# A change to a kernel

A Trainium2 kernel in raw Bass. Each change is traced through the code before it is run; then its result is given, and at the end why.

## The inputs

From the reference program:

~~~python
D_MODEL = 1024
BATCH = 1
SEQ = 256
DEPTH = 2
HEAD_DIM = 64
ROPE_DIM = HEAD_DIM // 4
ROPE_THETA = 500000.0
NORM_EPS = 1e-6
Q_BLOCK = 128
SCALE = HEAD_DIM ** -0.5
NEG = -1e30
FORCE = 1e9
NSA_HEADS = 5
CMP_BLOCK = 32
CMP_STRIDE = 16
CMP_HIDDEN = 128
SLC_BLOCK = 64
SLC_TOPN = 16
WIN = 512
DSA_HEADS = 5
IDX_HEADS = 8
IDX_DIM = 32
IDX_ROPE_DIM = IDX_DIM // 4
DSA_TOPK_MAX = 256
DIL_PAIRS = ((128, 1), (512, 4), (2048, 16))
DIL_HEADS_PER_GROUP = 2
DIL_HEADS = len(DIL_PAIRS) * DIL_HEADS_PER_GROUP
DIL_KEYS = DIL_PAIRS[0][0] // DIL_PAIRS[0][1] + 1
D_MIX = (NSA_HEADS + DSA_HEADS + DIL_HEADS) * HEAD_DIM
D_FF = 2816
CONV_WIDTH = 3
IN_SPLITS = (
    NSA_HEADS * HEAD_DIM,
    HEAD_DIM, HEAD_DIM,
    HEAD_DIM, HEAD_DIM,
    HEAD_DIM, HEAD_DIM,
    3 * NSA_HEADS,
    DSA_HEADS * HEAD_DIM, HEAD_DIM, HEAD_DIM,
    IDX_HEADS * IDX_DIM, IDX_DIM, IDX_HEADS,
    DIL_HEADS * HEAD_DIM, DIL_HEADS * HEAD_DIM, DIL_HEADS * HEAD_DIM,
)
DEPTH_2 = 1
def setup_inputs(seed=0):
    out = dict(first_inputs(seed))
    for name, value in second_inputs(seed + 1).items():
        if name != "x":
            out[name + "_2"] = value
    return out
def setup_inputs(seed=0):
    import zlib
    import numpy as np
    out = dict(_drawn_inputs(seed))
    spreads = {}
    factors = {'cmp_pos': 4.847,
     'conv_b': 3.905,
     'lru_b_a_2': 64.0,
     'lru_b_x_2': 52.181,
     'hgrn_norm_2': 3.982,
     'lru_conv_b_2': 4.097}
    for name, (base, spread) in spreads.items():
        noise = np.random.default_rng([zlib.crc32(name.encode()), seed]).standard_normal(out[name].shape)
        drawn = base * np.exp(spread * noise) if base else spread * noise
        out[name] = jnp.asarray(drawn.astype(out[name].dtype))
    for name, factor in factors.items():
        out[name] = (out[name] * factor).astype(out[name].dtype)
    return out
~~~

## The kernel

This version passes the check below. Parts that the changes do not touch are left out, as marked.

~~~python
from contextlib import ExitStack
from itertools import zip_longest
import numpy as np
import concourse.bass as bass
from concourse import mybir
F32 = mybir.dt.float32
F32R = mybir.dt.float32r
BF16 = mybir.dt.bfloat16
ALU = mybir.AluOpType
ACT = mybir.ActivationFunctionType
AX = mybir.AxisListType
D = 1024
# ... lines 13 to 84 left out
        self.owner.prev = (self.sem, self.n)
# ... lines 86 to 95 left out
        self.e, self.counting, self.seen, self.prev = e, counting, {}, None
    def wait_ge(self, sem, value):
        if self.seen.get(sem.name, 0) < value:
            self.e.wait_ge(sem, value)
            self.seen[sem.name] = value
# ... lines 101 to 105 left out
def program(nc, wst, prm, msk, prm2, gains, lvl, x, out):
    ctx = ExitStack()
    with ctx:
# ... lines 109 to 113 left out
        tile_at = {entry[1:5]: m for m, entry in enumerate(plan)}
# ... lines 115 to 133 left out
        sm = sb("sm", [128, 1152])
# ... lines 135 to 143 left out
        PB = [ctx.enter_context(nc.psum_tensor(f"pb{i}", [128, 512], F32)) for i in range(8)]
# ... lines 145 to 147 left out
        def par2(name):
            a, w = at2[name]
            return PQ[:, a:a + w]
# ... lines 151 to 168 left out
        def halves(bank):
            return PB[bank][:, :].rearrange("p (f q) -> p f q", f=2)
# ... lines 171 to 174 left out
        lam6 = [take(2) for _ in range(5)]
# ... lines 176 to 198 left out
        M = space(2048).rearrange("p (e q) -> p e q", e=8)
# ... lines 200 to 208 left out
        xc, T_r, T_i, aa = XN2
        xp, s2, s4 = (M[:, 2 * i:2 * i + 2, :] for i in range(3))
        pr, cv = M[:, 6:8, :], lf
# ... lines 212 to 261 left out
        def proj(l, b, t):
            if t and b not in (2, 3):
                return proj1[l, b]
            return proj0[l, b, t]
# ... lines 266 to 274 left out
        def full(slot, c, scale=1.0):
# ... lines 276 to 343 left out
            m = tile_at[l, "down", 10, 0]
# ... lines 345 to 359 left out
        def tensor_program(e):
            q = TQ
            free = [None] * 8
            def bank_free(b):
                if free[b] is not None:
                    q.wait_ge(*free[b])
# ... lines 366 to 388 left out
            def tokens_half(m, t, bank, k0, first, last, ready, high_first=None, between=None,
# ... lines 390 to 410 left out
                mm.then_inc(*(used(m) if t else half_used(m)))
# ... lines 412 to 414 left out
            def features(m, bank, j, k0, k1, ready):
# ... lines 416 to 426 left out
                if k1 == 8:
                    mm.then_inc(*(used(m) if j else half_used(m)))
# ... lines 429 to 444 left out
            def wide_features(m, bank, j, k0, k1, ready):
# ... lines 446 to 456 left out
                if k1 == 8:
# ... lines 458 to 460 left out
                    mm.then_inc(*(used(m) if j else half_used(m)))
# ... lines 462 to 464 left out
            def down(m, j, last):
# ... lines 466 to 471 left out
                for t in range(2):
# ... lines 473 to 481 left out
                    mm.then_inc(*(used(m) if t else half_used(m)))
            def down_quarter(l, t, n):
                m = tile_at[l, "down", 10, 0]
# ... lines 485 to 492 left out
                mm.then_inc(*(used(m) if t and n else half_used(m, t, n)))
# ... lines 494 to 503 left out
            def layer(l):
# ... lines 505 to 508 left out
                def project(b, k, banks):
                    by_tokens(tile_at[l, "in", b, k], banks, 4 * k, k == 0, k == 1, n1)
                    if k:
                        free[banks[0]], free[banks[1]] = proj(l, b, 0), proj(l, b, 1)
                def evicted(b):
                    q.wait_ge(*proj(l, b, 0))
                    q.wait_ge(*proj(l, b, 1))
                def transposed(first, last):
                    for n in range(first, last + 1):
                        b = PAIRB[n]
                        bank_free(b)
# ... lines 520 to 523 left out
                        free[b] = qk(l, n)
                def indexer(t):
# ... lines 526 to 528 left out
                    for h in range(4):
                        bank_free(4 + h)
# ... lines 531 to 536 left out
                    for h in range(4):
                        free[4 + h] = relu[l, t, h]
                def compress():
                    q.wait_ge(*pos_done[l])
                    q.wait_ge(*zeroed["PT"])
                    bank_free(4)
# ... lines 543 to 585 left out
                for j in range(11):
                    if j:
                        wide(tile_at[l, "up", j, 0], (0, 1), n2)
                        wide(tile_at[l, "up", 11 + j, 0], (2, 3), n2)
                        down(tile_at[l, "down", j - 1, 0], j - 1, False)
                    free[0], free[1], free[2], free[3] = (ff_sum[l, j, i] for i in range(4))
# ... lines 592 to 596 left out
            def attention(l, transposed, evicted):
                n1 = [hl_done[("n1", l), k] for k in range(8)]
                mix = [mix_hl[l, k // 2] for k in range(8)]
                def part(b, k, t):
                    tokens_half(tile_at[l, "in", b, k], t, 6 + t, 4 * k, k == 0, k == 1, n1)
                    if k:
                        free[6 + t] = proj(l, b, t)
# ... lines 604 to 623 left out
                def scores(p):
                    js = halves_of(p)
                    q.wait_ge(s_msk, 16)
                    for j in js:
# ... lines 628 to 634 left out
                        bank_free(j % 2)
# ... lines 636 to 644 left out
                    for j in js:
                        free[j % 2] = exped[l, j]
                def turned(p):
                    for j in halves_of(p):
                        b, n = 2 + j % 2, len(segments(j)) * (jobs[j][1] + 1) * 128
                        q.wait_ge(*normed[l, j])
                        bank_free(b)
# ... lines 652 to 654 left out
                        free[b] = pt_done(j)[l, j]
# ... lines 656 to 669 left out
                def values(p, *banks):
# ... lines 671 to 673 left out
                    for b in banks:
                        bank_free(b)
# ... lines 676 to 688 left out
                def keys_and_values():
# ... lines 690 to 694 left out
                    free[4] = cmp_v[l, "vbd"]
                def compressed_scores():
# ... lines 697 to 699 left out
                    bank_free(5)
# ... lines 701 to 705 left out
                    free[5] = cmp_v[l, "scores"]
                def compressed_turned():
                    q.wait_ge(*cmp_v[l, "softmax"])
                    bank_free(5)
# ... lines 710 to 712 left out
                    free[5] = ce_turned[l]
                def last_values():
# ... lines 715 to 717 left out
                    bank_free(7)
# ... lines 719 to 724 left out
                    mm.then_inc(*used(m))
                def last_values_turned():
# ... lines 727 to 731 left out
                    free[7] = dve[l, "last values"]
# ... lines 733 to 777 left out
                free[4], free[5] = mix_hl[l, 0], mix_hl[l, 1]
# ... lines 779 to 792 left out
                free[4], free[5], free[6], free[7] = (mix_hl[l, b] for b in range(4))
# ... lines 794 to 798 left out
                for b, bank in OUTB.items():
                    free[bank] = x_new[("out", l), b[0], b[1]]
                turn_half(("n2", l), 1, 0)
            def second_block():
# ... lines 803 to 808 left out
                for h in range(2):
                    for i in range(2):
                        free[TURNB["mp"][h][i]] = dve["scaled", 2 * h + i]
# ... lines 812 to 814 left out
                free[4], free[5] = dve["tokens", 0], dve["tokens", 1]
# ... lines 816 to 818 left out
                free[6] = dve["log f"]
                q.wait_ge(s_prm2, 16)
                def proj(j, bank, drained):
                    by_features(tile_at[2, "in", j, 0], bank, mp)
                    free[bank] = drained
                def products(i):
# ... lines 825 to 827 left out
                    for f in range(2):
                        b = 4 + 2 * (i % 2) + f
                        bank_free(b)
# ... lines 831 to 835 left out
                        free[b] = picked[i, f]
                def chunks_between():
                    q.wait_ge(*level_w["between"])
                    for f in range(2):
                        bank_free(4 + f)
                        e.matmul(PB[4 + f][:, 0:256].rearrange("p (h q) -> p h q", h=2), W[1][:, f, 0:128],
                                 Z[0][:, :, f, 128:256], start=True, stop=True).then_inc(*mm_small("between", f))
                        free[4 + f] = act["between", f]
                def scan_values():
                    for t in range(2):
# ... lines 846 to 848 left out
                        bank_free(4 + t)
# ... lines 850 to 856 left out
                        mm.then_inc(*mm_small("scan", t))
                        free[4 + t] = dve["scan out", t]
                def scan_turned():
                    q.wait_ge(*dve["scan gated"])
                    bank_free(6)
# ... lines 862 to 866 left out
                    mm.then_inc(*mm_small("scan turned"))
                    free[6] = gl_done["y", 3]
                deep = [lambda: products(0), lambda: products(1), lambda: products(2), lambda: products(3),
                        lambda: products(4), lambda: products(5), lambda: products(6), lambda: products(7),
                        chunks_between, scan_values, None, scan_turned]
# ... lines 872 to 878 stand in the diff
                    bank_free(6 + i)
                    for f in range(2):
# ... lines 881 to 896 stand in the diff
                    free[b] = gated[n, qq]
                def branch(n, half):
                    m = tile_at[2, "branch", BRANCHES[n], half]
# ... lines 900 to 902 left out
                    for e2 in (2 * half, 2 * half + 1):
                        b = branch_bank(n, e2)
                        bank_free(b)
# ... lines 906 to 912 left out
                        mm.then_inc(*(used(m) if e2 % 2 else half_used(m, e2)))
                        free[b] = b_used[n, e2]
                for n in range(4):
# ... lines 916 to 921 stand in the diff
                                    step()
                        branch(n, half)
                merged = [b_used["merged", k // 2] for k in range(8)]
# ... lines 925 to 928 left out
                for (t, n), b in DOWNB.items():
                    free[b] = b_used["post1", t, n]
# ... lines 931 to 936 left out
                for j in range(16):
                    b = 2 * (j % 2)
                    wide(tile_at[2, "up", j, 0], (b, b + 1), lp)
                    free[b], free[b + 1] = ff_sum[2, j, 0], ff_sum[2, j, 1]
                    if j:
                        down(tile_at[2, "down", j - 1, 0], j - 1, False)
                down(tile_at[2, "down", 15, 0], 15, True)
# ... lines 944 to 946 left out
        def scalar_program(e):
            q = SQ
            def split(m):
# ... lines 950 to 953 left out
                if slot_before(m) is not None:
                    q.wait_ge(*used[slot_before(m)])
                e.activation(whi[:, split_slot(m), 0:w], raw[:, m % RAW, 0:w], ACT.Copy).then_inc(*hi(m))
            def ahead(*tile):
                split(two_on(*tile))
            def square_half(n, h):
                ss = norm_of[n][:, 0:4]
                for t in range(2):
                    q.wait_ge(*stream_ready(n, t, h))
                    e.activation(squared(n, t, h), X[:, t, 512 * h:512 * h + 512], ACT.Square,
                                 scale=1.0 / 32, accum_out=ss[:, 2 * t + h:2 * t + h + 1]).then_inc(*squares(n, t, h))
            def high_half(n, h, gain):
                q.wait_ge(s_prm, 16)
                for b in (2 * h, 2 * h + 1):
                    q.wait_ge(*turned[n, b])
                    for i in range(2):
                        k = 2 * b + i
                        a = e.activation(hh[:, k, :], PB[TURNB[n[0]][h][b % 2]][:, i * L:i * L + L], ACT.Copy,
                                         scale=gain[:, k:k + 1])
                    a.then_inc(*hh_done(n, b))
            def diagonal(n):
                for t in range(2):
                    q.wait_ge(*powed[n, t])
                    e.activation(PT[:, 0, 128 * t:128 * t + 128], ident, ACT.Copy,
                                 scale=norm_of[n][:, 6 + t:7 + t]).then_inc(*diag(n, t))
            def layer(l):
                def project(b, t, bank):
                    c0, w = BLOCKS[b]
                    q.wait_ge(*(used if t else half_used)[tile_at[l, "in", b, 1]])
                    q.wait_ge(*powed[("n1", l), t])
                    e.activation(P[:, t, c0:c0 + w], PB[bank][:, 0:w], ACT.Copy,
                                 scale=norm_of["n1", l][:, 6 + t:7 + t]).then_inc(*proj0(l, b, t))
                def transposed(n):
                    b = PAIRB[n]
                    q.wait_ge(*mm_qk[l, n])
                    for i, (c, w, scale, copies) in enumerate(turn_pairs[n]):
                        for slot, r0, r1, rows in copies:
                            a = e.activation(QT[r1:r1 + rows, slot, :], PB[b][r0:r0 + rows, i * L:i * L + L], ACT.Copy,
                                             scale=scale)
                    a.then_inc(*qk_a(l, n))
                def indexer(t):
                    n = 128 * (t + 1)
                    q.wait_ge(*mm_idx[l, t])
                    for h in range(4):
# ... lines 998 to 1001 left out
                        e.activation(rl[:, h % 2, 0:2 * n], PB[4 + h][:, 0:2 * n], ACT.Relu,
                                     scale=0.0625).then_inc(*relu(l, t, h))
                if l == 0:
                    q.wait_ge(*landed(0))
                    for c in range(0, CH, 1024):
                        e.activation(whi[:, 0, c:c + 1024], raw[:, 0, c:c + 1024],
                                     ACT.Copy).then_inc(*(hi(0) if c else hi("first")))
                    high_half(("n1", 0), 0, par("n10"))
                    split(1)
                else:
                    ahead(0, "down", 10, 0)
# ... lines 1013 to 1019 left out
                for t in range(2):
                    q.wait_ge(*proj(l, 0, t))
                e.activation(gs, P[:, :, C_G:C_G + 15], ACT.Exp, scale=-1.0).then_inc(*gate_exp(l))
# ... lines 1023 to 1044 left out
                if l == 0:
                    e.activation(lam6[0], par("lam"), ACT.Abs).then_inc(*act())
                    q.wait_ge(*q.prev)
                    e.activation(lam6[1], lam6[0], ACT.Exp, scale=-1.0).then_inc(*act("lam"))
                for j in range(11):
                    ahead(l, "up", j, 0)
                    for i in range(2):
                        q.wait_ge(*(used if i else half_used)[tile_at[l, "up", j, 0]])
                        if j:
                            q.wait_ge(*ff_conv[l, j - 1])
                        e.activation(ua[:, i, :], PB[i][:, L:2 * L], ACT.Copy).then_inc(*ff_low(l, j, i))
                    ahead(l, "up", 11 + j, 0)
                    if j:
                        q.wait_ge(*gl_done[tile_at[l, "down", j - 1, 0]])
                    q.wait_ge(*ff_sum[l, j, "scaled"])
                    for i in range(2):
                        f = 2 * j + i
                        e.activation(cc[:, i, :], ua[:, i, :], ACT.Identity, scale=cw[:, 3 * f + 2:3 * f + 3],
                                     bias=cbp[:, f:f + 1]).then_inc(*ff_cc(l, j, i))
                    if j:
                        q.wait_ge(*ff_glu[l, j - 1])
# ... lines 1066 to 1072 stand in the diff
                    q.wait_ge(*ff_glu[l, j])
# ... lines 1074 to 1079 stand in the diff
                        k, t, hs = jobs[j]
                        b, n = j % 2, 128 * (t + 1)
                        q.wait_ge(*maxed[l, j])
# ... lines 1083 to 1093 left out
                def turned(p):
                    for j in halves_of(p):
# ... lines 1096 to 1101 left out
                        e.activation(turned_at(j)[:, 0:n], PB[2 + j % 2][:, 0:n], ACT.Copy).then_inc(*pt_a(l, j))
                def shares():
                    for i in range(2):
                        s = segment(DI, i, 1)[0]
                        q.wait_ge(*dve[l, i, "least"])
                        e.activation(f6[:, 3 * i:3 * i + 3], nm[:, s:s + 3], ACT.Exp, scale=-1.0,
                                     bias=z4[:, i:i + 1]).then_inc(*act(l, i, "share"))
                def mixed(b):
                    q.wait_ge(*mm_val[l, 5 if b < 2 else LAST])
                    e.activation(hh[:, 2 * b:2 * b + 2, :], PB[4 + b][:, :].rearrange("p (k q) -> p k q", k=2),
                                 ACT.Copy).then_inc(*mix_hh(l, b))
                ahead(l, "in", 2, 0)
                q.wait_ge(*cmp_v[l, "gelu in"])
                e.activation(h3, h2, ACT.Tanh, scale=float(np.sqrt(2.0 / np.pi))).then_inc(*tanh_h(l))
# ... lines 1116 to 1126 left out
                e.activation(QT[0:80, CT, :], PB[5][0:80, 0:256], ACT.Copy).then_inc(*ce_turned(l))
# ... lines 1128 to 1140 left out
                q.wait_ge(*used[tile_at[l, "in", 5, 0]])
                q.wait_ge(*scored[l, 0, 3])
                e.activation(rl[0:64, 0, 0:256], PB[7][0:64, 0:256], ACT.Copy).then_inc(*last_v(l))
# ... lines 1144 to 1159 left out
            def post_square(n, t, c, done):
                q.wait_ge(*done(t, c))
                e.activation(E[:, 2 * t + c, :], PB[DOWNB[t, c]][:, :], ACT.Square, scale=1.0 / 32,
                             accum_out=norm_of[n][:, 2 * t + c:2 * t + c + 1]).then_inc(*squares(n, t, c))
            def keep_y(n, src):
                if n >= 2:
                    q.wait_ge(*used[tile_at[2, "branch", BRANCHES[n - 2], 1]])
                e.activation(gh[:, n % 2, :, :], src, ACT.Copy).then_inc(*gh_done("y", n))
            def second_block():
                n, gain = ("mp", 2), par("gf")
                ahead(1, "down", 10, 0)
# ... lines 1171 to 1177 left out
                for b in range(4):
                    q.wait_ge(*dve["scaled", b])
                    q.wait_ge(*used[tile_at[2, "tok", 0, b // 2]])
                    e.activation(hh[:, 2 * b:2 * b + 2, :], scaled[:, 2 * b:2 * b + 2, :], ACT.Copy).then_inc(*hh_done("in", b))
                ahead(2, "in", 4, 0)
                for t in range(2):
                    q.wait_ge(*used[tile_at[2, "tok", 0, 1]])
                    e.activation(vt[:, t, :], PB[4 + t][:, 0:256], ACT.Copy, scale=norm_of[n][:, 6 + t:7 + t])
                    q.wait_ge(*dve["half scales"])
                    e.activation(g1[:, t, :], PB[4 + t][:, 256:512], ACT.Tanh,
                                 scale=norm_of[n][:, t:t + 1]).then_inc(*act("tokens", t))
                def scan_branch():
                    ab, l1 = dd
                    q.wait_ge(*used[tile_at[2, "in", 4, 0]])
                    e.activation(ab, halves(6), ACT.Abs).then_inc(*act())
                    q.wait_ge(*q.prev)
                    e.activation(l1, ab, ACT.Exp, scale=-1.0).then_inc(*act())
                    q.wait_ge(*q.prev)
                    e.activation(ab, l1, ACT.Ln, bias=1.0).then_inc(*act("log"))
                    q.wait_ge(*dve["log f"])
                    e.activation(l1, lf, ACT.Exp).then_inc(*act("f"))
                    yield
                    q.wait_ge(*used[tile_at[2, "in", 3, 0]])
                    e.activation(qs, halves(7), ACT.Copy).then_inc(*act("q"))
# ... lines 1202 to 1213 left out
                    for f in range(2):
                        q.wait_ge(*mm_small["between", f])
                        e.activation(sc[:, f, :], PB[4 + f][:, 0:256], ACT.Copy).then_inc(*act("between", f))
                    yield
                    for t in range(2):
                        q.wait_ge(*mm_small["scan", t])
                        q.wait_ge(*b_used[1, 3, "sum"])
                        e.activation(dd[0][:, t, :], PB[4 + t][:, 0:256], ACT.Square).then_inc(*act("scan square", t))
                    yield
                    yield
                    q.wait_ge(*mm_small["scan turned"])
                    keep_y(3, halves(6))
                    yield
                deep = scan_branch()
                next(deep)
# ... lines 1229 to 1235 stand in the diff
                for f in range(2):
# ... lines 1237 to 1248 stand in the diff
                    for f in range(2):
# ... lines 1250 to 1281 stand in the diff
                        for qq in gates_of(n == 0, half):
                            ahead(2, "gate", k, qq)
                            q.wait_ge(*used[tile_at[2, "gate", k, qq]])
                            if n >= 2:
# ... lines 1286 to 1293 stand in the diff
                        ahead(2, "branch", k, half)
                        if n == 1 and half:
                            q.wait_ge(*dve["lru out"])
                            keep_y(2, th[:, :, :])
                        for e2 in (2 * half, 2 * half + 1) if n == 3 else ():
                            q.wait_ge(*b_used[n, e2, "sum"])
                            if half:
                                q.wait_ge(*used[tile_at[2, "gate", k, 3]])
                            e.activation(merged_at(e2)[0], M[:, 2 * e2:2 * e2 + 2, :], ACT.Copy,
                                         scale=0.5).then_inc(*hh_done("merged", e2))
# ... lines 1304 to 1306 left out
                summed_by = lambda t, n: (used if t else half_used)[tile_at[2, "out", n, 1]]
# ... lines 1308 to 1313 left out
                high_half(n, 0, par2("lp"))
                high_half(n, 1, par2("lp"))
                square_half(n, 0)
                square_half(n, 1)
                for j in range(16):
# ... lines 1319 to 1321 left out
                    if j >= 2:
                        q.wait_ge(*used[tile_at[2, "down", j - 2, 0]])
                    e.activation(gh[:, j % 2, :, :], z, ACT.Copy).then_inc(*gh_done(tile_at[2, "down", j, 0]))
                    if j:
                        ahead(2, "down", j - 1, 0)
                ahead(2, "down", 15, 0)
                for t in range(2):
                    for c in range(2):
                        post_square("post2", t, c, lambda t, n: (used if t else half_used)[tile_at[2, "down", 15, 0]])
# ... lines 1331 to 1333 left out
        def vector_program(e):
            q = VQ
            def split(m):
# ... lines 1337 to 1340 left out
                if slot_before(m) is not None:
                    q.wait_ge(*used[slot_before(m)])
                e.tensor_tensor(wlo[:, split_slot(m), 0:w], raw[:, m % RAW, 0:w], whi[:, split_slot(m), 0:w].bitcast(F32),
                                ALU.subtract).then_inc(*lo_v(m))
            def ahead(*tile):
                split(two_on(*tile))
# ... lines 1347 to 1364 left out
            def summed(l, j, i, dst):
# ... lines 1366 to 1369 left out
                q.wait_ge(*(used if i else half_used)[tile_at[l, "up", j, 0]])
                e.tensor_reduce(dst, PB[2 * (j % 2) + i][:, :].rearrange("p (h q) -> p q h", h=2), AX.X,
                                ALU.add).then_inc(*ff_sum(l, j, i))
            def add_out(l, t, n):
                m, xs = tile_at[l, "out", n, 1], X[:, t, 512 * n:512 * n + 512]
                q.wait_ge(*(used if t else half_used)[m])
                e.tensor_tensor(xs, xs, PB[OUTB[t, n]][:, :], ALU.add).then_inc(*x_new(("out", l), t, n))
            def add_down(l, t, n):
# ... lines 1378 to 1380 left out
                e.scalar_tensor_tensor(xs, PB[DOWNB[t, n]][:, :], norm_of["n2", l][:, 6 + t:7 + t], xs, ALU.mult,
                                       ALU.add).then_inc(*x_new(("down", l), t, n))
            def decay():
                lam = par("lam")
                ab, z, z2, p, sp = lam6
# ... lines 1386 to 1410 left out
            def layer(l):
                def project(b, bank):
                    c0, w = BLOCKS[b]
                    q.wait_ge(*used[tile_at[l, "in", b, 1]])
# ... lines 1415 to 1417 left out
                def transposed(n):
                    b = PAIRB[n]
                    q.wait_ge(*mm_qk[l, n])
                    for i, (c, w, scale, copies) in enumerate(turn_pairs[n]):
                        for slot, r0, r1, rows in copies:
                            v = e.tensor_scalar(QT[r1:r1 + rows, slot, :], PB[b][r0:r0 + rows, i * L:i * L + L], scale, None,
# ... lines 1424 to 1463 left out
                if l == 0:
# ... lines 1465 to 1472 left out
                    for h in range(2):
                        q.wait_ge(s_xh[h], 32)
                        for t in range(2):
                            xs = X[:, t, 512 * h:512 * h + 512]
                            e.scalar_tensor_tensor(XN[:, t, 512 * h:512 * h + 512], xs, 1.0 / D, xs, ALU.mult, ALU.mult,
                                                   accum_out=norm_of[n1][:, 2 * t + h:2 * t + h + 1]).then_inc(*dve("square", t, h))
                    for t in range(2):
                        q.wait_ge(*dve["square", t, 1])
                        mean(n1, t)
                    split(1)
                else:
# ... lines 1484 to 1488 left out
                    ahead(0, "down", 10, 0)
# ... lines 1490 to 1494 left out
                q.wait_ge(*proj(l, 0, 0))
                q.wait_ge(*proj(l, 0, 1))
# ... lines 1497 to 1527 left out
                for t in range(2):
                    q.wait_ge(*proj(l, 1, t))
# ... lines 1530 to 1647 left out
                for j in range(11):
# ... lines 1649 to 1659 left out
                    for i in range(2):
                        f = 2 * j + i
                        ap, c = ua[:, i, :], cc[:, i, :]
                        q.wait_ge(*ff_cc[l, j, i])
                        e.scalar_tensor_tensor(c[:, 1:L], ap[:, 0:L - 1], cw[:, 3 * f + 1:3 * f + 2], c[:, 1:L], ALU.mult,
                                               ALU.add).then_inc(*dve())
# ... lines 1666 to 1672 stand in the diff
                    for i in range(2):
                        summed(l, j, 2 + i, uu[:, i, :])
                    q.wait_ge(*q.prev)
                    e.scalar_tensor_tensor(th[:, :, :], th[:, :, :], 0.5, uu, ALU.mult, ALU.mult).then_inc(*ff_glu(l, j))
                    m = tile_at[l, "down", j, 0]
# ... lines 1678 to 1680 left out
                    if l == 0 and j == 4:
                        decay()
                    if l and j == 4:
# ... lines 1684 to 1689 stand in the diff
                        k, t, hs = jobs[j]
                        b, n, ns = j % 2, 128 * (t + 1), len(segments(j))
                        q.wait_ge(*mm_score[l, j])
# ... lines 1693 to 1770 left out
            def second_block():
# ... lines 1772 to 1827 left out
                def scan_branch():
                    ab, l1 = dd
                    q.wait_ge(*act["log"])
                    e.scalar_tensor_tensor(lf, halves(6), 0.0, ab, ALU.min, ALU.subtract).then_inc(*dve("log f"))
                    q.wait_ge(*act["f"])
                    e.tensor_scalar(ks, l1, -1.0, 1.0, ALU.mult, ALU.add).then_inc(*dve("keys"))
                    q.wait_ge(*dve["log f"])
                    for f in range(2):
                        v = e.tensor_tensor_scan(bs[:, f, :], par2("reset"), lf[:, f, :], 0.0, ALU.mult, ALU.add)
# ... lines 1837 to 1906 left out
                    q.wait_ge(*act["scan square", 1])
# ... lines 1908 to 1920 left out
                    q.wait_ge(*mm_small["scan turned"])
                    keep_y(3, halves(6))
# ... lines 1923 to 1932 left out
                q.wait_ge(*q.prev)
                q.wait_ge(s_prm2, 16)
                for t in range(2):
# ... lines 1936 to 1942 stand in the diff
                    for j in (1, 2, 3):
                        if f + j > 1:
                            q.wait_ge(*q.prev)
# ... lines 1946 to 1976 stand in the diff
                        e.tensor_tensor(o[:, :, w:L], i[:, :, w:L], i[:, :, 0:L - w], ALU.add).then_inc(*dve())
                    else:
                        e.tensor_copy(o[:, 0:w], i[:, 0:w])
                        e.tensor_tensor(o[:, w:L], i[:, w:L], i[:, 0:L - w], ALU.add).then_inc(*dve())
                q.wait_ge(*act["pool in"])
                more(s2, xp, 1, True)
                q.wait_ge(*q.prev)
                more(s4, s2, 2, True)
                q.wait_ge(*q.prev)
# ... lines 1986 to 2004 stand in the diff
                        if f + j > 1:
                            q.wait_ge(*q.prev)
# ... lines 2007 to 2020 stand in the diff
                                going = next(deep, "end") != "end"
                        m = tile_at[2, "branch", k, half]
                        ahead(2, "branch", k, half)
                        if n == 1 and half:
                            q.wait_ge(*dve["lru"])
                            e.scalar_tensor_tensor(th[:, :, :], th[:, :, :], 0.5, T_r, ALU.mult, ALU.mult).then_inc(*dve("lru out"))
                            keep_y(2, th[:, :, :])
                        for e2 in (2 * half, 2 * half + 1):
                            q.wait_ge(*(used[m] if e2 % 2 else half_used[m, e2]))
                            q.wait_ge(*gated[n, e2])
                            gt, ms = GT[:, n % 2, 2 * e2:2 * e2 + 2, :], M[:, 2 * e2:2 * e2 + 2, :]
                            e.scalar_tensor_tensor(gt if n else ms, gt, 1.0, halves(branch_bank(n, e2)), ALU.add,
# ... lines 2033 to 2053 left out
                low_half(n, 0, par2("lp"))
                low_half(n, 1, par2("lp"))
# ... lines 2056 to 2063 left out
                for j in range(16):
                    ahead(2, "up", j, 0)
                    z = (cc, th)[j % 2][:, :, :]
                    m = tile_at[2, "down", j, 0]
# ... lines 2068 to 2073 left out
                    if j:
                        ahead(2, "down", j - 1, 0)
                ahead(2, "down", 15, 0)
# ... lines 2077 to 2093 left out
        def pool_program(e):
            q = GQ
            def split(m):
# ... lines 2097 to 2100 left out
                if slot_before(m) is not None:
                    q.wait_ge(*used[slot_before(m)])
# ... lines 2103 to 2107 left out
            def root(n):
# ... lines 2109 to 2119 left out
            for l in range(2):
                root(("n1", l))
                m = ahead_to(m, l, "in", 2, 1)
                for t in range(2):
                    q.wait_ge(*proj(l, 2, t))
# ... lines 2125 to 2127 left out
                for t in range(2):
                    q.wait_ge(*proj(l, 3, t))
# ... lines 2130 to 2133 left out
                root(("n2", l))
                m = ahead_to(m, l, "down", 10, 0)
# ... lines 2136 to 2143 left out
            q.wait_ge(*dve["log f"])
# ... lines 2145 to 2151 left out
            root("post1")
            m = ahead_to(m, 2, "down", 15, 0)
            root("post2")
# ... lines 2155 to 2222 left out
def lay_weights(inputs, plan):
    w_in, w_up, w_down, w_out, cw1 = (np.asarray(inputs[k]) for k in ("w_in", "w_up", "w_down", "w_out", "cmp_w1"))
    o = np.cumsum([0, 320, 64, 64, 64, 64, 64, 64, 15, 320, 64, 64, 256, 32, 8, 384, 384, 384])
    aq, akc, avc, aks, avs, akw, avw, ag, bq, bk, bv, biq, bik, biw, cq, ck, cv = (
        list(range(o[i], o[i + 1])) for i in range(17))
    cols = [biq, bik, biw, ag, 1, akc, avc, bk, 8, aq, aks, akw, bq, cq, ck, avs, avw, bv, cv]
# ... lines 2229 to 2242 left out
    for m, (_, l, name, j, k, w) in enumerate(plan):
# ... lines 2244 to 2255 left out
        elif name == "down":
# ... lines 2257 to 2301 left out
def lay_second(inputs):
# ... lines 2303 to 2311 left out
    for name, src in (("lcb", "lru_conv_b"), ("psc", "pool_scale")):
        put(name, g[src].reshape(2, 128).T)
    put("hn", np.broadcast_to(np.tile(g["hgrn_norm"], 4), (128, 256)))
    for name, src, b in (("wa", "lru_w_a", 32), ("wx", "lru_w_x", 32), ("pw", "pool_w", 64)):
# ... lines 2316 to 2346 left out
~~~

## The check

Each version is built for the chip and then run in the instruction-level simulator with its race detector on. The run must end, and the outputs must be finite and agree with the reference within bounds. A version can fail by a data race, a semaphore race, a deadlock, NaN or inf, wrong values, a read of memory that it has not written, or a refusal by the build. The simulator fills memory that was never written with NaN and refuses most reads of bytes that still belong to an earlier tile.

## Change 1, to the kernel above

~~~diff
--- before.py
+++ after.py
@@ -872,7 +872,7 @@
                 proj(3, 7, act["q"])
                 proj(0, 0, dve["lru conv"])
                 proj(1, 1, act["gelu in"])
-                proj(2, 0, act["pool in"])
+                proj(2, 2, act["pool in"])
                 for i, name in enumerate(("wa", "wx")):
                     wm = par2(name).rearrange("p (f c) -> p f c", f=2)
                     q.wait_ge(*dve["lru conv"])
@@ -881,16 +881,17 @@
                         mm = e.matmul(PB[6 + i][:, 256 * f:256 * f + 256], wm[:, f, :], xc[:, f, :], start=True, stop=True)
                     mm.then_inc(*mm_small(name))
                     free[6 + i] = act[name]
-                proj(7, 1, dve["conv out"])
-                proj(8, 2, act["conv in"])
-                proj(9, 3, dve["conv prod"])
-                pw = par2("pw").rearrange("p (f c) -> p f c", f=2)
-                q.wait_ge(*dve["pool diff"])
-                bank_free(6)
-                for f in range(2):
-                    mm = e.matmul(PB[6][:, 256 * f:256 * f + 256], pw[:, f, :], s2[:, f, :], start=True, stop=True)
-                mm.then_inc(*mm_small("pool"))
-                free[6] = act["pool out"]
+                proj(7, 3, dve["conv out"])
+                proj(8, 0, act["conv in"])
+                proj(9, 1, dve["conv prod"])
+                def pool_mixed():
+                    pw = par2("pw").rearrange("p (f c) -> p f c", f=2)
+                    q.wait_ge(*dve["pool diff"])
+                    bank_free(6)
+                    for f in range(2):
+                        mm = e.matmul(PB[6][:, 256 * f:256 * f + 256], pw[:, f, :], s2[:, f, :], start=True, stop=True)
+                    mm.then_inc(*mm_small("pool"))
+                    free[6] = act["pool out"]
                 def gate(n, qq):
                     b = gate_bank(n, qq)
                     by_features(tile_at[2, "gate", BRANCHES[n], qq], b, mp)
@@ -916,6 +917,8 @@
                     for half in range(2):
                         for qq in gates_of(n == 0, half):
                             gate(n, qq)
+                            if n == 0 and qq == 2:
+                                pool_mixed()
                             if deep:
                                 step = deep.pop(0)
                                 if step:
@@ -1066,7 +1069,7 @@
                     for i in range(2):
                         q.wait_ge(*(used if i else half_used)[tile_at[l, "up", 11 + j, 0]])
                         e.activation(uu[:, i, :], PB[2 + i][:, L:2 * L], ACT.Copy).then_inc(*ff_low(l, j, 2 + i))
-                    if j:
+                    if 0 < j < 10:
                         ahead(l, "down", j - 1, 0)
                     q.wait_ge(*ff_conv[l, j])
                     e.activation(th[:, :, :], cc[:, :, :], ACT.Tanh, scale=0.5).then_inc(*ff_tanh(l, j))
@@ -1074,6 +1077,7 @@
                     if j >= 2:
                         q.wait_ge(*used[tile_at[l, "down", j - 2, 0]])
                     e.activation(gh[:, j % 2, :, :], th[:, :, :], ACT.Copy).then_inc(*gh_done(tile_at[l, "down", j, 0]))
+                ahead(l, "down", 9, 0)
             def attention(l, transposed, project):
                 def weights(p):
                     for j in halves_of(p):
@@ -1229,7 +1233,6 @@
                 ahead(2, "in", 3, 0)
                 next(deep)
                 ahead(2, "in", 0, 0)
-                ahead(2, "in", 1, 0)
                 lcw, lcb = par2("lcw"), par2("lcb")
                 q.wait_ge(s_prm2, 16)
                 q.wait_ge(*used[tile_at[2, "in", 0, 0]])
@@ -1237,12 +1240,16 @@
                     a = e.activation(xc[:, f, :], PB[0][:, 256 * f:256 * f + 256], ACT.Identity,
                                      scale=lcw[:, 4 * f + 3:4 * f + 4], bias=lcb[:, f:f + 1])
                 a.then_inc(*act("xc"))
+                ahead(2, "in", 1, 0)
                 q.wait_ge(*used[tile_at[2, "in", 1, 0]])
                 e.activation(cc[:, :, :], halves(1), ACT.Copy)
                 e.activation(th[:, :, :], halves(1), ACT.Square).then_inc(*act("gelu in"))
+                ahead(2, "in", 2, 0)
                 q.wait_ge(*dve["gelu in"])
                 e.activation(th[:, :, :], th[:, :, :], ACT.Tanh, scale=float(np.sqrt(2.0 / np.pi))).then_inc(*act("gelu"))
-                ahead(2, "in", 2, 0)
+                q.wait_ge(*used[tile_at[2, "in", 2, 0]])
+                e.activation(xp, halves(2), ACT.Copy).then_inc(*act("pool in"))
+                ahead(2, "in", 7, 0)
                 for i, (dst, name) in enumerate(((T_r, "wa"), (T_i, "wx"))):
                     q.wait_ge(*mm_small[name])
                     q.wait_ge(*dve["half biases"])
@@ -1250,32 +1257,24 @@
                         a = e.activation(dst[:, f, :], PB[6 + i][:, 256 * f:256 * f + 256], ACT.Tanh, scale=0.5,
                                          bias=hb[:, 2 * i + f:2 * i + f + 1])
                     a.then_inc(*act(name))
-                ahead(2, "in", 7, 0)
                 q.wait_ge(*dve["log a"])
                 e.activation(aa, T_r, ACT.Exp).then_inc(*act("a"))
                 q.wait_ge(*act["a"])
                 e.activation(T_r, T_r, ACT.Tanh).then_inc(*act("tanh a"))
-                q.wait_ge(*used[tile_at[2, "in", 2, 0]])
-                e.activation(xp, halves(0), ACT.Copy).then_inc(*act("pool in"))
                 ahead(2, "in", 8, 0)
-                q.wait_ge(*dve["lru square"])
-                e.activation(xc, xc, ACT.Sqrt, scale=-1.0).then_inc(*act("lru root"))
+                q.wait_ge(*used[tile_at[2, "in", 8, 0]])
+                e.activation(pr, halves(0), ACT.Copy).then_inc(*act("conv in"))
                 ahead(2, "in", 9, 0)
-                psc = par2("psc")
-                q.wait_ge(*mm_small["pool"])
-                q.wait_ge(*dve["pool diff"])
-                for f in range(2):
-                    a = e.activation(s4[:, f, :], PB[6][:, 256 * f:256 * f + 256], ACT.Copy, scale=psc[:, f:f + 1])
-                a.then_inc(*act("pool out"))
-                q.wait_ge(*used[tile_at[2, "in", 8, 0]])
-                e.activation(pr, halves(2), ACT.Copy).then_inc(*act("conv in"))
                 scw = par2("scw")
                 q.wait_ge(*dve["conv prod"])
                 for f in range(2):
                     a = e.activation(cv[:, f, :], pr[:, f, :], ACT.Copy, scale=scw[:, 3 * f + 2:3 * f + 3])
                 a.then_inc(*act("conv"))
+                q.wait_ge(*dve["lru square"])
+                e.activation(xc, xc, ACT.Sqrt, scale=-1.0).then_inc(*act("lru root"))
                 q.wait_ge(*dve["conv out"])
                 keep_y(0, cv)
+                psc = par2("psc")
                 going = True
                 for n, k in enumerate(BRANCHES):
                     for half in range(2):
@@ -1286,8 +1285,14 @@
                                 q.wait_ge(*(b_used[0, qq] if n == 2 else b_used[1, qq, "sum"]))
                             e.activation(GT[:, n % 2, 2 * qq:2 * qq + 2, :], halves(gate_bank(n, qq)), ACT.Tanh,
                                          scale=0.5).then_inc(*gated(n, qq))
-                            if n == 0 and qq == 0:
-                                q.wait_ge(*act["pool out"])
+                            if n == 0 and qq == 3:
+                                q.wait_ge(*mm_small["pool"])
+                                q.wait_ge(*dve["pool diff"])
+                                for f in range(2):
+                                    a = e.activation(s4[:, f, :], PB[6][:, 256 * f:256 * f + 256], ACT.Copy,
+                                                     scale=psc[:, f:f + 1])
+                                a.then_inc(*act("pool out"))
+                                q.wait_ge(*q.prev)
                                 keep_y(1, s4)
                             if going:
                                 going = next(deep, "end") != "end"
@@ -1666,7 +1671,7 @@
                         q.wait_ge(*q.prev)
                         e.scalar_tensor_tensor(c[:, 2:L], ap[:, 0:L - 2], cw[:, 3 * f:3 * f + 1], c[:, 2:L], ALU.mult,
                                                ALU.add).then_inc(*(ff_conv(l, j) if i else dve()))
-                    if j:
+                    if 0 < j < 10:
                         ahead(l, "down", j - 1, 0)
                     q.wait_ge(*ff_tanh[l, j])
                     e.scalar_tensor_tensor(th[:, :, :], th[:, :, :], 1.0, cc[:, :, :], ALU.add, ALU.mult).then_inc(*dve())
@@ -1684,6 +1689,7 @@
                         q.wait_ge(s_gb, 16)
                         e.tensor_tensor(gain_sq, gb[:, :], gb[:, :], ALU.mult).then_inc(*dve("gain squares"))
                         e.tensor_tensor(par("gf"), par("gf"), par("mp"), ALU.mult).then_inc(*dve("gains"))
+                ahead(l, "down", 9, 0)
             def attention(l):
                 def highest(p):
                     for j in halves_of(p):
@@ -1936,7 +1942,6 @@
                     v = e.scalar_tensor_tensor(g1[:, t, :], g1[:, t, :], z[:, t:t + 1], par2("hn"), ALU.mult, ALU.mult)
                 v.then_inc(*dve())
                 ahead(2, "in", 0, 0)
-                ahead(2, "in", 1, 0)
                 lcw = par2("lcw")
                 q.wait_ge(*act["xc"])
                 for f in range(2):
@@ -1946,31 +1951,14 @@
                         e.scalar_tensor_tensor(xc[:, f, j:L], PB[0][:, 256 * f:256 * f + L - j],
                                                lcw[:, 4 * f + 3 - j:4 * f + 4 - j], xc[:, f, j:L], ALU.mult,
                                                ALU.add).then_inc(*(dve("lru conv") if f and j == 3 else dve()))
+                ahead(2, "in", 1, 0)
                 q.wait_ge(*act["gelu in"])
                 e.tensor_scalar(th[:, :, :], th[:, :, :], 0.044715, 1.0, ALU.mult, ALU.add).then_inc(*dve())
                 q.wait_ge(*q.prev)
                 e.tensor_tensor(th[:, :, :], th[:, :, :], cc[:, :, :], ALU.mult).then_inc(*dve("gelu in"))
+                ahead(2, "in", 2, 0)
                 q.wait_ge(*act["gelu"])
                 e.scalar_tensor_tensor(th[:, :, :], th[:, :, :], 1.0, cc[:, :, :], ALU.add, ALU.mult).then_inc(*dve("gelu"))
-                ahead(2, "in", 2, 0)
-                q.wait_ge(*act["wx"])
-                for f in range(2):
-                    v = e.tensor_scalar(T_r[:, f, :], T_r[:, f, :], 1.0, lam6[4][:, f:f + 1], ALU.add, ALU.mult)
-                v.then_inc(*dve("log a"))
-                ahead(2, "in", 7, 0)
-                q.wait_ge(*act["tanh a"])
-                e.scalar_tensor_tensor(T_i, T_i, 1.0, xc, ALU.add, ALU.mult).then_inc(*dve())
-                q.wait_ge(*q.prev)
-                e.tensor_tensor(xc, aa, aa, ALU.mult).then_inc(*dve())
-                q.wait_ge(*q.prev)
-                e.scalar_tensor_tensor(xc, xc, 1.0, T_r, ALU.add, ALU.mult).then_inc(*dve("lru square"))
-                q.wait_ge(*act["lru root"])
-                e.scalar_tensor_tensor(T_i, T_i, 0.5, xc, ALU.mult, ALU.mult).then_inc(*dve())
-                q.wait_ge(*q.prev)
-                for f in range(2):
-                    v = e.tensor_tensor_scan(T_r[:, f, :], aa[:, f, :], T_i[:, f, :], 0.0, ALU.mult, ALU.add)
-                v.then_inc(*dve("lru"))
-                ahead(2, "in", 8, 0)
                 def more(o, i, w, full_rank):
                     if full_rank:
                         e.tensor_copy(o[:, :, 0:w], i[:, :, 0:w])
@@ -1986,19 +1974,30 @@
                 more(s8, s4[:, 1, :], 4, False)
                 q.wait_ge(*q.prev)
                 more(s16[64:128, :], s8[64:128, :], 8, False)
+                ahead(2, "in", 7, 0)
+                q.wait_ge(*act["wx"])
+                for f in range(2):
+                    v = e.tensor_scalar(T_r[:, f, :], T_r[:, f, :], 1.0, lam6[4][:, f:f + 1], ALU.add, ALU.mult)
+                v.then_inc(*dve("log a"))
                 rc = par2("rcnt").rearrange("p (f q) -> p f q", f=2)
-                q.wait_ge(*q.prev)
                 e.tensor_tensor(s2[0:64, 0, :], s2[0:64, 0, :], rc[0:64, 0, :], ALU.mult)
                 e.tensor_tensor(s2[64:128, 0, :], s4[64:128, 0, :], rc[64:128, 0, :], ALU.mult)
                 e.tensor_tensor(s2[0:64, 1, :], s8[0:64, :], rc[0:64, 1, :], ALU.mult)
                 e.tensor_tensor(s2[64:128, 1, :], s16[64:128, :], rc[64:128, 1, :], ALU.mult).then_inc(*dve())
                 q.wait_ge(*q.prev)
                 e.tensor_tensor(s2, s2, xp, ALU.subtract).then_inc(*dve("pool diff"))
-                ahead(2, "in", 9, 0)
+                q.wait_ge(*act["tanh a"])
+                e.scalar_tensor_tensor(T_i, T_i, 1.0, xc, ALU.add, ALU.mult).then_inc(*dve())
+                q.wait_ge(*q.prev)
+                e.tensor_tensor(xc, aa, aa, ALU.mult).then_inc(*dve())
+                q.wait_ge(*q.prev)
+                e.scalar_tensor_tensor(xc, xc, 1.0, T_r, ALU.add, ALU.mult).then_inc(*dve("lru square"))
+                ahead(2, "in", 8, 0)
                 scw = par2("scw")
                 q.wait_ge(*act["conv in"])
                 q.wait_ge(*used[tile_at[2, "in", 9, 0]])
-                e.tensor_tensor(pr, pr, halves(3), ALU.mult).then_inc(*dve("conv prod"))
+                e.tensor_tensor(pr, pr, halves(1), ALU.mult).then_inc(*dve("conv prod"))
+                ahead(2, "in", 9, 0)
                 q.wait_ge(*act["conv"])
                 for f in range(2):
                     for j in (1, 2):
@@ -2007,14 +2006,20 @@
                         e.scalar_tensor_tensor(cv[:, f, j:L], pr[:, f, 0:L - j], scw[:, 3 * f + 2 - j:3 * f + 3 - j],
                                                cv[:, f, j:L], ALU.mult, ALU.add).then_inc(*dve())
                 q.wait_ge(*q.prev)
-                e.tensor_tensor(cv, cv, halves(1), ALU.mult).then_inc(*dve("conv out"))
+                e.tensor_tensor(cv, cv, halves(3), ALU.mult).then_inc(*dve("conv out"))
+                q.wait_ge(*act["lru root"])
+                e.scalar_tensor_tensor(T_i, T_i, 0.5, xc, ALU.mult, ALU.mult).then_inc(*dve())
                 keep_y(0, cv)
+                q.wait_ge(*q.prev)
+                for f in range(2):
+                    v = e.tensor_tensor_scan(T_r[:, f, :], aa[:, f, :], T_i[:, f, :], 0.0, ALU.mult, ALU.add)
+                v.then_inc(*dve("lru"))
                 going = True
                 for n, k in enumerate(BRANCHES):
                     for half in range(2):
                         for qq in gates_of(n == 0, half):
                             ahead(2, "gate", k, qq)
-                            if n == 0 and qq == 0:
+                            if n == 0 and qq == 3:
                                 q.wait_ge(*act["pool out"])
                                 keep_y(1, s4)
                             if going:
~~~

### Trace

1. The hunks, in order.
- PE: `proj(2, 0…)` becomes `proj(2, 2…)`. Projections 7, 8 and 9 move to banks 3, 0 and 1. The pool matmul on bank 6 becomes `pool_mixed()`, called after gate (0, 2).
- ScalarE and VectorE, feed-forward: `ahead(l, "down", 9, 0)` moves from inside trip j=10 to after the loop.
- ScalarE, second block: `ahead` calls move. "pool in" is read from bank 2 before the `wa` tanh, "conv in" from bank 0, and the Sqrt follows the conv scaling. "pool out" and `keep_y(1, s4)` move to n=0, qq=3, with a wait on `q.prev`.
- VectorE, second block: `ahead` calls move. The `more` chain (s2, s4, s8, s16) now runs before "log a". One `q.wait_ge(*q.prev)` ahead of the `rc` products is gone. "conv prod" reads bank 1 and "conv out" bank 3. The last LRU steps follow the conv. The wait on "pool out" moves to qq=3.

2. Do the new banks match their drains?
- Bank 0: projection 0 is drained by `dve["lru conv"]`, then projection 8 by `act["conv in"]`, read as `halves(0)`.
- Bank 1: projection 1 is drained by `act["gelu in"]`, whose increment is on the second of the two reads. Projection 9 is drained by `dve["conv prod"]`, read as `halves(1)`.
- Bank 2: projection 2 goes to `act["pool in"]`, read as `halves(2)`.
- Bank 3: projection 7 goes to `dve["conv out"]`, read as `halves(3)`. The VectorE read comes after its wait on `used[... "in", 9 ...]`. PE issues 9 after 7, and the Trainium skill's TensorE page says matmuls complete in program order, so 7 has landed.
All four pairs agree.

3. Does moving the `down 9` split starve PE? The printed PE loop runs up 10, up 21, down 9, with down 10 to follow. If `two_on` means two tiles ahead, `ahead(down 9)` prepares a tile beyond down 10. Both engines place it after down 10's operands are produced. In trip 10 the remaining printed waits concern `ff_*` and `used[down 8]`, and neither needs that split. No cycle shows; `two_on` itself is left out.

4. Is there a wait cycle in the second block?
- ScalarE: xc, split after 1, gelu in, split after 2, wait `dve["gelu in"]`, gelu, pool in, split after 7, wa and wx.
- VectorE: lru conv, split after 1, gelu in, split after 2, gelu, pool in, `more` chain, split after 7, wait wx, log a.
- PE: 0, 1, 2, wa, wx, 7, 8, 9.
PE reaches wx needing only `dve["lru conv"]` and earlier drains. ScalarE's "tanh a" needs "log a", which VectorE issues before it waits for "tanh a". "conv prod" needs "conv in" and `used[9]`, whose bank 1 was freed by "gelu in". The Sqrt needs "lru square", issued before "conv prod". "conv out" precedes VectorE's wait for the root, and ScalarE issues that root before waiting for "conv out". The order closes without a cycle.

5. Can bank 6 block `pool_mixed()`? PE issues gate 0, products(0) on banks 4 and 5, gate 1, products(1) on banks 6 and 7, gate 2, then `bank_free(6)`, which now waits for `picked[1, 0]`. VectorE stops for "pool out" only at qq=3, after three `next(deep)` calls at qq=0, 1 and 2. ScalarE also has three behind it. If picked[1] is made within those steps, PE proceeds; those lines are left out. `free[6] = act["pool out"]` then protects bank 6 from products(3).

6. Are s2 and s4 still alive when used late? `ms = M[:, 2 * e2:2 * e2 + 2, :]` for n=0 overwrites s2 at e2=1 and s4 at e2=2. If `gates_of(True, 0)` gives all four gates, both reads precede the writes. If it gave only 0 and 1, s2 would be lost before `pool_mixed`. The function is left out, so no finding rests on it. On ScalarE, "pool out" writes s4 and the new `q.wait_ge(*q.prev)` orders `keep_y(1, s4)` behind it.

7. What replaces the removed wait before the `rc` products? The final chain step is `more(s16[64:128, :], s8[64:128, :], 8, False)`. It issues a copy to `o[:, 0:8]` and an add to `o[:, 8:L]`, the latter with `.then_inc(*dve())`. Call its count N. The wait before that call covers s8, s4 and s2, at N-1. No printed VectorE wait then asks for N. Next come:
- `ahead(2, "in", 7, 0)`: the printed wait is `used[slot_before(m)]`, a PE count; the unseen lines of `split` presumably cover landing and the high half;
- `q.wait_ge(*act["wx"])`: ScalarE's wx follows `mm_small["wx"]`, which follows `dve["lru conv"]`, older than the chain;
- two `tensor_scalar` instructions, the last with `dve("log a")`, at N+1, not waited for;
- three `rc` products, then `e.tensor_tensor(s2[64:128, 1, :], s16[64:128, :], rc[64:128, 1, :], ALU.mult)`.
That last product reads s16, whose writes are covered only by count N or a later one of VectorE.

8. Could another engine carry N back transitively? PE learns of VectorE's progress past the chain through the low half made in `ahead(7)`, needed for a projection after wx; `pool diff` is later still. ScalarE's first wait beyond the chain is `dve["log a"]`, after wx. The wait on act["wx"] therefore cannot imply N. The wait on `q.prev` after the fourth product comes after the read.

9. Does the engine order it anyway? The skill's VectorE page says the drain does not make a same-engine read-after-write safe, and names a semaphore or one intervening DVE op as what removed the stale read in its measurement. Several ops intervene here, so silicon would probably give right values. The race detector asks for ordering, however. The kernel shows that discipline: `q.wait_ge(*dve["log f"])` stands before the scan of `lf` although the `ks` instruction lies between. An unordered pair on s16[64:128] remains.

10. Do the other reordered VectorE pairs hold? T_i times xc gives T_i, then `keep_y(0, cv)`, then `q.wait_ge(*q.prev)` before the scan: a later count on the same in-order engine covers T_i. `cv` in `keep_y` is presumably ordered through ScalarE's high half, which waited for "conv out"; its body on VectorE is left out. "pool diff" waits for the four products. The `T_i` update follows "tanh a", and each later xc step waits for the one before.

11. Weighing: banks, drains and wait order hold in the printed lines. Steps 5 and 6 leave possible faults resting on unseen lines. The fault met first is the s16 read with no wait for its producer, present on every schedule. The forecast is a reported data race in SBUF on VectorE; the doubt is whether the detector counts intervening instructions as ordering.

Verdict before the run: it fails with a data race (chance of passing: 27 in 100).

### Result

The version failed with a data race.

~~~text
RaceCondition: Single-core race (core 0)
READ(sm) without proper synchronization with prior op WRITE(sm) which is DVE instruction #964, but this READ is only synchronized with DVE instructions through #963.
Prior Instruction I-9986 : DVE TensorCopy wait:S[dve]>=342 out=[dt.float32@sm_set+74040:[[1152, 64], [1, 8]]] in=[dt.float32@sm_set+73784:[[1152, 64], [1, 8]]] 
Current Instruction I-9997 : DVE TensorTensor out=[dt.float32@PQ_set+702746:[[10880, 64], [1, 256]]] in=[dt.float32@sm_set+74040:[[1152, 64], [1, 256]], dt.float32@PQ_set+697626:[[10880, 64], [1, 256]]] op=AluOpType.mult  update:S[dve]++1
~~~

## Trying a fix

Step 7 found this fault. DVE I-9997 is the fourth `rc` product; it reads 64 rows of `sm` at 74040, `s16`, written by TensorCopy I-9986, #964. Its ordering ends at #963. A wait on `q.prev` after "log a" also covers the chain's last add.

~~~diff
--- before.py
+++ after.py
@@ -1981,4 +1981,5 @@
                 v.then_inc(*dve("log a"))
                 rc = par2("rcnt").rearrange("p (f q) -> p f q", f=2)
+                q.wait_ge(*q.prev)
                 e.tensor_tensor(s2[0:64, 0, :], s2[0:64, 0, :], rc[0:64, 0, :], ALU.mult)
                 e.tensor_tensor(s2[64:128, 0, :], s4[64:128, 0, :], rc[64:128, 0, :], ALU.mult)
~~~

At the restored line `q.prev` is the count of "log a", issued on VectorE after both `s16` writes, so every `rc` product is ordered behind them. The wait needs only work already issued on its own engine, adds no increment and closes no cycle. A second fault may have been hidden: the late reads of `s2` and `s4`, and bank 6 in `pool_mixed()`, rest on left-out lines. The printed pairs hold, so a pass is likely. Chance of passing: 80 in 100.

The patched version passed the check.

The run confirms that the wait before the `rc` products clears the reported race and that no second fault stops the simulator; the patched version was not run on a chip. It cures the fault and keeps the change's moves. It also holds the products behind "log a", whose result they do not read. Waiting directly after the `more(s16[64:128, :], ...)` call would likely serve too. No hunk was tested alone.

## Why change 1 failed

The rule that decides comes from the message: a read must be synchronized with the prior write, on one engine too. Before the change, `q.wait_ge(*q.prev)` stood between the last `more` call and the `rc` products, with no other VectorE work between them but the `rc` view.

On a chip harm is unlikely (not run). The skill's VectorE page says the drain is no fence, yet one intervening DVE op removed the stale read it measured. Here at least two `tensor_scalar` and three products follow the add.

The trace in hindsight. The forecast was right. Step 7 decided it, and step 8 closed the transitive path through ScalarE and PE. The message names the 8-element copy; the step listed both writes of the chain's last call.

With the wait at 342 as N-1, N is likely 343. The step's "N+1" for "log a" assumes that the split inside `ahead(2, "in", 7, 0)` adds no count on the same semaphore; where `lo_v` counts is left out.

Steps 3, 5, 6 and the `keep_y` part of 10 rested on left-out lines. The patched version keeps all of those moves and passes the check, which settles those doubts for the simulator. Step 11's doubt is settled as well: the detector did not count the intervening instructions as ordering.

To carry over. When a block is moved so that other instructions fall between a producer and its reader on VectorE, check that an explicit drain of VectorE behind the producer, or a wait for the producer's own count, for a later one of VectorE, or for another engine's event that is itself ordered behind the producer, still stands before the read. Intervening instructions and a wait on another engine's older event did not satisfy this race detector.
